# A change to a kernel

A Trainium2 kernel in Tile. Each change is traced through the code before it is run; then its result is given, and at the end why.

## The inputs

From the reference program:

~~~python
D_MODEL = 1024
BATCH = 1
SEQ = 1024
DEPTH = 1
N_META = 16
EPS = 1e-6
SSM_D_INNER = 2 * D_MODEL
SSM_HEAD_DIM = 64
SSM_HEADS = SSM_D_INNER // SSM_HEAD_DIM
SSM_GROUPS = 4
SSM_STATE = 128
SSM_CONV = 4
SSM_CHUNK = 128
SSM_CONV_DIM = SSM_D_INNER + 2 * SSM_GROUPS * SSM_STATE
MLA_HEADS = 8
MLA_Q_LORA = D_MODEL // 2
MLA_KV_LORA = D_MODEL // 4
MLA_NOPE = 128
MLA_ROPE = 64
MLA_V = 128
ROPE_THETA = 10000.0
Q_BLOCK = 128
D_FF = 4 * D_MODEL
IN_SPLITS = [SSM_D_INNER, SSM_CONV_DIM, SSM_HEADS, MLA_Q_LORA, MLA_KV_LORA, MLA_ROPE, D_MODEL, D_MODEL]
IN_DIM = sum(IN_SPLITS)
kernel_name = "hybrid_ssd_mla_meta_block"
_first_inputs = setup_inputs
~~~

The reference program's inputs, by name, type and shape:

~~~text
x: float32 [1, 1024, 1024]
meta_tokens: float32 [16, 1024]
norm_mix_w: float32 [1, 1024]
w_in: float32 [1, 1024, 8032]
conv_w: float32 [1, 4, 3072]
conv_b: float32 [1, 3072]
dt_bias: float32 [1, 32]
a_log: float32 [1, 32]
d_skip: float32 [1, 32]
ssm_norm_w: float32 [1, 2048]
q_norm_w: float32 [1, 512]
kv_norm_w: float32 [1, 256]
w_uq: float32 [1, 512, 1536]
w_ukv: float32 [1, 256, 2048]
w_branch_ssm: float32 [1, 2048, 1024]
w_branch_mla: float32 [1, 1024, 1024]
w_out: float32 [1, 1024, 1024]
norm_mlp_w: float32 [1, 1024]
w_mlp_up: float32 [1, 1024, 4096]
w_mlp_down: float32 [1, 4096, 1024]
final_norm_w: float32 [1024]
~~~

## The kernel

This version passes the check below. Parts that the changes do not touch are left out, as marked.

~~~python
from contextlib import ExitStack
import numpy as np
import concourse.bass as bass
import concourse.tile as tile
from concourse import mybir
from concourse._compat import with_exitstack
from concourse.masks import make_identity
F32 = mybir.dt.float32
F32R = mybir.dt.float32r
AF = mybir.ActivationFunctionType
ALU = mybir.AluOpType
AX = mybir.AxisListType
PSUM = bass.MemoryType.PSUM
DRAM = bass.MemoryType.DRAM
P = 128
D = 1024
S = 1024
NM = 16
L = S + NM
NT = S // P
KD = D // P
EPS = 1e-6
XBC, DT0, CQ, CKV, KR, GATE = 2048, 5120, 5152, 5664, 5920, 5984
HEADS, NG, HPG = 32, 4, 8
QH, NOPE, ROPE, DV = 8, 128, 64, 128
SCALE = float((NOPE + ROPE) ** -0.5)
DFF = 4096
CH3 = [(0, 348), (348, 346), (694, 346)]
CH2 = [(0, 512), (512, 512)]
TILES = [(NM, 0)] + [(P, NM + P * i) for i in range(NT)]
@with_exitstack
def hybrid_block(ctx: ExitStack, tc: tile.TileContext, a: dict, stop: str = ""):
    nc = tc.nc
    pe, act, dve, pool, sp = nc.tensor, nc.scalar, nc.vector, nc.gpsimd, nc.sync
    def f(ap):
        return ap.bitcast(F32)
    const = ctx.enter_context(tc.tile_pool(name="const", bufs=1))
    dram = ctx.enter_context(tc.tile_pool(name="dram", bufs=1, space=DRAM))
    stage = ctx.enter_context(tc.tile_pool(name="stage", bufs=3))
    whl = ctx.enter_context(tc.tile_pool(name="whl", bufs=4))
    ident = const.tile([P, P], F32, name="ident")
    make_identity(nc, ident)
    nhalf = const.tile([P, 9], F32, name="nhalf")
    pool.memset(nhalf, -0.5)
    d_cq = dram.tile([P, 2, 4, S], F32R, name="d_cq")
    d_ckv = dram.tile([P, 2, 2, L], F32R, name="d_ckv")
    d_kr = dram.tile([P, 2, L], F32R, name="d_kr")
    d_qp = dram.tile([P, QH, S], F32R, name="d_qp")
    d_z = dram.tile([P, 16, S], F32, name="d_z")
    d_g = dram.tile([P, 16, S], F32, name="d_g")
    d_acs = dram.tile([NT * HEADS, P], F32, name="d_acs")
    d_y = dram.tile([P, 2, 16, S], F32R, name="d_y")
    d_o = dram.tile([P, 2, 8, S], F32R, name="d_o")
    d_m = dram.tile([P, 2, 8, S], F32R, name="d_m")
    def split_sbuf(hi, lo, src):
        act.copy(out=hi, in_=src)
        dve.tensor_tensor(out=lo, in0=src, in1=f(hi), op=ALU.subtract)
    def wunit(src, dims, hl_pool=None):
        st = stage.tile([P, 1024], F32, tag="st", name="st")
# ... lines 60 to 62 left out
        if len(src.shape) == 4:
            for k in range(dims[0]):
                sp.dma_start(out=sv[:, k], in_=src[:, k])
        else:
            sp.dma_start(out=sv if len(src.shape) == 3 else st, in_=src)
        w = (hl_pool or whl).tile([P, 2, 1024], F32R, tag="w", name="w")
        split_sbuf(w[:, 0, :], w[:, 1, :], st)
        return [w[:, j, :].rearrange(pat, **kw) for j in (0, 1)]
    def pair_units(w_dram, col, nk=8):
        us = [
            wunit(w_dram[4 * P * q : 4 * P * (q + 1), col : col + 256].rearrange("(k p) c -> p k c", p=P), (4, 256))
            for q in range(nk // 4)
        ]
        return lambda j, k: [u[:, k % 4, j * P : (j + 1) * P] for u in us[k // 4]]
    def single_unit(w_dram, col):
        u = wunit(w_dram[:, col : col + P].rearrange("(k p) c -> p k c", p=P), (8, P))
        return lambda j, k: [v[:, k, :] for v in u]
    def mm(out, l, r, start, stop):
        pe.matmul(out=out, lhsT=l, rhs=r, start=start, stop=stop)
    def mm3(outs, wk, xk, nk):
        for c, o in enumerate(outs):
            for k in range(nk):
                wh, wl = wk(k)
                mm(o, wh, xk(0, k, c), k == 0, False)
                mm(o, wh, xk(1, k, c), False, False)
                mm(o, wl, xk(0, k, c), False, k == nk - 1)
    def split_psum(hi, lo, ps):
        act.copy(out=hi, in_=ps)
        dve.tensor_tensor(out=lo, in0=ps, in1=f(hi), op=ALU.subtract)
    def rstd(pl, ss, n, eps, tag):
        T = ss.shape[0]
        r = pl.tile([P, 1], F32, tag=tag, name=tag)
        dve.tensor_scalar(out=r[:T], in0=ss, scalar1=1.0 / n, scalar2=eps, op0=ALU.mult, op1=ALU.add)
        pool.tensor_tensor(out=r[:T], in0=r[:T], in1=nhalf[:T, 0:1], op=ALU.pow)
        return r[:T]
    rside = tc.using_default_side("right")
    with rside:
        up = ctx.enter_context(ExitStack())
        upool = up.enter_context(tc.tile_pool(name="upool", bufs=1, reuse_waits="tile"))
        uT = upool.tile([P, 2, KD, L], F32R, name="uT")
    ssd = ExitStack()
    sk = ssd.enter_context(tc.tile_pool(name="sk", bufs=1))
    pmm = ssd.enter_context(tc.tile_pool(name="pmm", bufs=3, space=PSUM))
    pc = ssd.enter_context(tc.tile_pool(name="pc", bufs=5, space=PSUM))
    dtv = sk.tile([P, 9, HEADS], F32, name="dtv")
    wdec = sk.tile([P, 9, HEADS], F32, name="wdec")
    acs = sk.tile([P, 9, HEADS], F32, name="acs")
    eacs = sk.tile([P, 9, HEADS], F32, name="eacs")
    cdec = sk.tile([P, 9, HEADS], F32, name="cdec")
    tri = sk.tile([P, P], F32, name="tri")
    ones = sk.tile([P, P], F32, name="ones")
    dskip = sk.tile([P, HEADS], F32, name="dskip")
    cw = sk.tile([P, 24, 4], F32, name="cw")
    cb = sk.tile([P, 24], F32, name="cb")
    pool.memset(ones, 1.0)
    dtr = sk.tile([P, 9, HEADS], F32, name="dtr")
    krr = sk.tile([P, 9, ROPE], F32, name="krr")
    alog = sk.tile([P, HEADS], F32, name="alog")
    rope_c = sk.tile([P, 9, 32], F32, name="rope_c")
    rope_s = sk.tile([P, 9, 32], F32, name="rope_s")
    pool.memset(krr, 0.0)
    pool.memset(dtr, 0.0)
    xsp = ssd.enter_context(tc.tile_pool(name="xsp", bufs=4, reuse_waits="tile"))
    sd1 = ssd.enter_context(tc.tile_pool(name="sd1", bufs=1, reuse_waits="tile"))
    gtp = ssd.enter_context(tc.tile_pool(name="gtp", bufs=3, reuse_waits="tile"))
    raws = [sd1.tile([P, L + 3], F32, name=f"raw{j}") for j in range(2)]
    def normed(pl, dst, src, w, n, T, tag):
        ss = pl.tile([P, 1], F32, tag="ss" + tag, name="ss")
        act.activation(out=dst, in_=src, func=AF.Square, accum_out=ss[:T])
        r = rstd(pl, ss[:T], n, EPS, "r" + tag)
        dve.scalar_tensor_tensor(out=dst, in0=src, scalar=r, in1=w[:T], op0=ALU.mult, op1=ALU.mult)
    with ExitStack() as pa:
        ap1 = pa.enter_context(tc.tile_pool(name="ap1", bufs=1))
        ap2 = pa.enter_context(tc.tile_pool(name="ap2", bufs=2))
        mixw = ap1.tile([P, D], F32, name="mixw")
        kvw = ap1.tile([P, 256], F32, name="kvw")
        dtb = ap1.tile([P, HEADS], F32, name="dtb")
        t1w = ap1.tile([P, KD, 2, 352], F32R, name="t1w")
        def load_x(i):
            T, off = TILES[i]
            xt = ap2.tile([P, D], F32, tag="xt", name="xt", bufs=4)
            sp.dma_start(out=xt[:T], in_=a["meta"] if i == 0 else a["x"][off - NM : off - NM + T, :])
            return xt
        xts = {i: load_x(i) for i in range(2)}
        sp.dma_start(out=mixw, in_=a["mix_w"].partition_broadcast(P))
        for i in range(2, 4):
            xts[i] = load_x(i)
        for k0, n in ((0, 3), (3, 3), (6, 2)):
            st = stage.tile([P, 1024], F32, tag="st", name="st")
            v = st[:, : 320 * n].rearrange("p (k c) -> p k c", c=320)
            rows = a["w_in"][k0 * P : (k0 + n) * P, CKV : CKV + 320]
            sp.dma_start(out=v, in_=rows.rearrange("(k p) c -> p k c", p=P))
            split_sbuf(t1w[:, k0 : k0 + n, 0, :320], t1w[:, k0 : k0 + n, 1, :320], v)
        st = stage.tile([P, 1024], F32, tag="st", name="st")
        v = st[:, :256].rearrange("p (k c) -> p k c", k=KD)
        sp.dma_start(out=v, in_=a["w_in"][:, DT0 : DT0 + HEADS].rearrange("(k p) c -> p k c", p=P))
        split_sbuf(t1w[:, :, 0, 320:], t1w[:, :, 1, 320:], v)
        sp.dma_start(out=kvw, in_=a["kv_w"].partition_broadcast(P))
        sp.dma_start(out=dtb, in_=a["dt_bias"].partition_broadcast(P))
        sp.dma_start(out=alog, in_=a["a_log"].partition_broadcast(P))
        first_pair = pair_units(a["w_in"], XBC)
        sp.dma_start(out=tri, in_=a["tri"])
        sp.dma_start(out=dskip, in_=a["d_skip"].partition_broadcast(P))
        sp.dma_start(out=cw, in_=a["conv_w"])
        sp.dma_start(out=cb, in_=a["conv_b"])
        sp.dma_start(out=rope_c, in_=a["rope_c"])
        sp.dma_start(out=rope_s, in_=a["rope_s"])
        dve.tensor_scalar(out=cw, in0=cw, scalar1=0.5, scalar2=None, op0=ALU.mult)
        dve.tensor_scalar(out=cb, in0=cb, scalar1=0.5, scalar2=None, op0=ALU.mult)
        def transposed_u(i):
            T, off = TILES[i]
            xt = xts.pop(i)
            if i + 4 < 9:
                xts[i + 4] = load_x(i + 4)
            xn = ap2.tile([P, D], F32, tag="xn", name="xn")
            normed(ap2, xn[:T], xt[:T], mixw, D, T, "x")
            for h in range(2):
                tp = pc.tile([P, 4, P], F32, tag="c", name="tp")
                for j in range(4):
                    k = 4 * h + j
                    pe.transpose(out=tp[:, j, :T], in_=xn[:T, k * P : (k + 1) * P], identity=ident[:T, :T])
                ks = slice(4 * h, 4 * h + 4)
                split_psum(uT[:, 0, ks, off : off + T], uT[:, 1, ks, off : off + T], tp[:, :, :T])
        def keys_and_dt(i):
            T, off = TILES[i]
            pb = pc.tile([P, 512], F32, tag="c", name="pb")
            for k in range(KD):
                uh, ul = (uT[:, j, k, off : off + T] for j in (0, 1))
                for w, us in ((0, uh), (1, uh), (0, ul)):
                    first, last = k == 0 and us is uh and w == 0, k == KD - 1 and us is ul
                    mm(pb[:T, :352], us, t1w[:, k, w, :], first, last)
            dve.tensor_copy(out=krr[:T, i, :], in_=pb[:T, 256:320])
            dve.tensor_tensor(out=dtr[:T, i, :], in0=pb[:T, 320:352], in1=dtb[:T], op=ALU.add)
            ckn = ap2.tile([P, 256], F32, tag="ckn", name="ckn", bufs=1)
            normed(ap2, ckn[:T], pb[:T, :256], kvw, 256, T, "k")
            tp = pc.tile([P, 4, P], F32, tag="c", name="tp")
            for k in range(2):
                pe.transpose(out=tp[:, k, :T], in_=ckn[:T, k * P : (k + 1) * P], identity=ident[:T, :T])
            ckT = ap2.tile([P, 2, 2, P], F32R, tag="ckT", name="ckT", bufs=1)
            split_psum(ckT[:, 0, :, :T], ckT[:, 1, :, :T], tp[:, :2, :T])
            pool.dma_start(out=d_ckv[:, :, :, off : off + T], in_=ckT[:, :, :, :T])
        transposed_u(0)
        for i in range(9):
            if i < 8:
                transposed_u(i + 1)
            keys_and_dt(i)
    def steps_and_rotary_keys():
        with ExitStack() as pa:
            ap1 = pa.enter_context(tc.tile_pool(name="ap3", bufs=1, reuse_waits="tile"))
            def tmp9(tag):
                return ap1.tile([P, 9, HEADS], F32, tag=tag, name=tag)
            e, s, s2, q = (tmp9(t) for t in ("sp_e", "sp_s", "sp_s2", "sp_q"))
            dve.scalar_tensor_tensor(out=e, in0=dtr, scalar=-1.0, in1=dtr, op0=ALU.mult, op1=ALU.min)
            act.activation(out=e, in_=e, func=AF.Exp)
            dve.tensor_scalar(out=s, in0=e, scalar1=2.0, scalar2=None, op0=ALU.add)
            dve.reciprocal(out=s, in_=s)
            dve.tensor_tensor(out=s, in0=s, in1=e, op=ALU.mult)
            dve.tensor_tensor(out=s2, in0=s, in1=s, op=ALU.mult)
            dve.tensor_scalar(out=q, in0=s2, scalar1=1.0 / 15, scalar2=None, op0=ALU.mult)
            for n in (13, 11, 9, 7, 5, 3):
                dve.scalar_tensor_tensor(out=q, in0=q, scalar=1.0 / n, in1=s2, op0=ALU.add, op1=ALU.mult)
            dve.scalar_tensor_tensor(out=q, in0=q, scalar=1.0, in1=s, op0=ALU.add, op1=ALU.mult)
            dve.tensor_scalar(out=e, in0=dtr, scalar1=0.0, scalar2=None, op0=ALU.max)
            dve.scalar_tensor_tensor(out=dtv, in0=q, scalar=2.0, in1=e, op0=ALU.mult, op1=ALU.add)
            act.activation(out=alog, in_=alog, func=AF.Exp)
            dta = tmp9("sp_s")
            dve.scalar_tensor_tensor(
                out=dta, in0=dtv, scalar=-1.0, in1=alog[:, None, :].to_broadcast([P, 9, HEADS]), op0=ALU.mult, op1=ALU.mult
            )
            pt = pc.tile([P, 2, 256], F32, tag="c", name="pt")
            real = dta[:, 1:, :].rearrange("p c h -> p (c h)")
            pe.matmul(out=pt[:, 0, :], lhsT=tri, rhs=real, start=True, stop=True)
            pe.matmul(out=pt[:, 1, :], lhsT=ones, rhs=real, start=True, stop=True)
            pm = pc.tile([P, 2, HEADS], F32, tag="c", name="pm")
            pe.matmul(out=pm[:, 0, :], lhsT=tri[:NM, :], rhs=dta[:NM, 0, :], start=True, stop=True)
            pe.matmul(out=pm[:, 1, :], lhsT=ones[:NM, :], rhs=dta[:NM, 0, :], start=True, stop=True)
            ptv = pt.rearrange("p q (c h) -> p q c h", h=HEADS)
            dve.tensor_copy(out=acs[:, 1:, :], in_=ptv[:, 0])
            dve.tensor_copy(out=acs[:, 0, :], in_=pm[:, 0, :])
            act.activation(out=cdec[:, 1:, :], in_=ptv[:, 1], func=AF.Exp)
            act.activation(out=cdec[:, 0, :], in_=pm[:, 1, :], func=AF.Exp)
            dve.tensor_tensor(out=wdec[:, 1:, :], in0=ptv[:, 1], in1=acs[:, 1:, :], op=ALU.subtract)
            dve.tensor_tensor(out=wdec[:, 0, :], in0=pm[:, 1, :], in1=acs[:, 0, :], op=ALU.subtract)
            act.activation(out=wdec, in_=wdec, func=AF.Exp)
            dve.tensor_tensor(out=wdec, in0=wdec, in1=dtv, op=ALU.mult)
            act.activation(out=eacs, in_=acs, func=AF.Exp)
            pt = pc.tile([P, 2, P], F32, tag="c", name="pt2")
            for j in range(2):
                pe.transpose(out=pt[:, j, :], in_=acs[:, 1 + 4 * j : 5 + 4 * j, :].rearrange("p c h -> p (c h)"), identity=ident)
            acsT = ap1.tile([P, 2, P], F32, name="acsT")
            dve.tensor_copy(out=acsT, in_=pt)
            sp.dma_start(out=d_acs.rearrange("(j r) l -> r j l", j=2), in_=acsT)
            def t32(tag):
                return ap1.tile([P, 9, 32], F32, tag=tag, name=tag)
            kro = ap1.tile([P, 9, ROPE], F32, name="kro")
            x1, x2 = krr[:, :, :32], krr[:, :, 32:]
            w1, w2 = t32("kr1"), t32("kr2")
            dve.tensor_tensor(out=w1, in0=x1, in1=rope_c, op=ALU.mult)
            dve.tensor_tensor(out=w2, in0=x2, in1=rope_s, op=ALU.mult)
            dve.tensor_tensor(out=kro[:, :, :32], in0=w1, in1=w2, op=ALU.subtract)
            dve.tensor_tensor(out=w1, in0=x2, in1=rope_c, op=ALU.mult)
            dve.tensor_tensor(out=w2, in0=x1, in1=rope_s, op=ALU.mult)
            dve.tensor_tensor(out=kro[:, :, 32:], in0=w1, in1=w2, op=ALU.add)
            krd = ap1.tile([P, 9, 2, 2, ROPE], F32R, name="krd")
            for d in range(2):
                split_sbuf(krd[:, :, 0, d, :], krd[:, :, 1, d, :], kro)
            krT = ap1.tile([P, 2, L], F32R, name="krT")
            for j in range(2):
                for lo, hi in ((0, 1), (1, 5), (5, 9)):
                    pt = pc.tile([P, 512], F32, tag="c", name="pk")
                    o0, n = TILES[lo][1], 0
                    for i in range(lo, hi):
# ... lines 275 to 278 left out
                        n += T
                    act.copy(out=krT[:, j, o0 : o0 + n], in_=pt[:, :n])
            pool.dma_start(out=d_kr, in_=krT)
    def compressed_queries():
        with ExitStack() as pa:
            ap1 = pa.enter_context(tc.tile_pool(name="ap4", bufs=1, reuse_waits="tile"))
            ap2 = pa.enter_context(tc.tile_pool(name="ap5", bufs=1, reuse_waits="tile"))
            qw = ap1.tile([P, 512], F32, name="qw")
            sp.dma_start(out=qw, in_=a["q_w"].partition_broadcast(P))
            cqw = ap1.tile([P, KD, 2, 512], F32R, name="cqw")
            for j in range(4):
                st = stage.tile([P, 1024], F32, tag="st", name="st")
# ... lines 291 to 293 left out
                split_sbuf(cqw[:, 2 * j : 2 * j + 2, 0, :], cqw[:, 2 * j : 2 * j + 2, 1, :], v)
            uq = a["w_uq"].rearrange("(k p) (h c) -> p k h c", p=P, c=NOPE + ROPE)
            wr = [wunit(uq[:, :, h0 : h0 + 4, NOPE:], (4, 4, ROPE)) for h0 in (0, 4)]
            for i in range(NT):
                ts = slice(NM + P * i, NM + P * (i + 1))
                pq = pc.tile([P, 512], F32, tag="c", name="pq")
                for k in range(KD):
                    for j, w in ((0, 0), (0, 1), (1, 0)):
                        mm(pq, uT[:, j, k, ts], cqw[:, k, w, :], k == 0 and (j, w) == (0, 0), k == KD - 1 and j == 1)
                cqn = ap2.tile([P, 512], F32, tag="cqn", name="cqn")
                normed(ap2, cqn, pq, qw, 512, P, "q")
                tp = pc.tile([P, 4, P], F32, tag="c", name="tp")
                for k in range(4):
                    pe.transpose(out=tp[:, k, :], in_=cqn[:, k * P : (k + 1) * P], identity=ident)
                cqT = ap2.tile([P, 2, 4, P], F32R, tag="cqT", name="cqT")
                split_psum(cqT[:, 0], cqT[:, 1], tp)
                pool.dma_start(out=d_cq[:, :, :, P * i : P * (i + 1)], in_=cqT)
                pr = pc.tile([P, 512], F32, tag="c", name="pr")
                for q in range(2):
                    o = pr[:, 256 * q : 256 * (q + 1)]
                    for k in range(4):
                        for j, w in ((0, 0), (0, 1), (1, 0)):
                            v = wr[q][w][:, k].rearrange("p h c -> p (h c)")
                            mm(o, cqT[:, j, k, :], v, k == 0 and (j, w) == (0, 0), k == 3 and j == 1)
                v = pr.rearrange("p (h c) -> p h c", c=ROPE)
                x1, x2 = v[:, :, :32], v[:, :, 32:]
                cc = rope_c[:, i + 1, None, :].to_broadcast([P, QH, 32])
                sn = rope_s[:, i + 1, None, :].to_broadcast([P, QH, 32])
                qr = ap2.tile([P, QH, ROPE], F32, tag="qr", name="qr")
                for o, op, x, y in ((0, ALU.subtract, x1, x2), (32, ALU.add, x2, x1)):
                    t = [ap2.tile([P, QH, 32], F32, tag=f"rt{n}", name="rt") for n in range(2)]
# ... lines 325 to 327 left out
                qs = ap2.tile([P, QH, 2, ROPE], F32R, tag="qs", name="qs")
                split_sbuf(qs[:, :, 0, :], qs[:, :, 1, :], qr)
                qT = ap2.tile([P, QH, P], F32R, tag="qT", name="qT")
                for q in range(2):
                    pt = pc.tile([P, 4, P], F32, tag="c", name="pqt")
                    for h in range(4):
                        pe.transpose(out=pt[:, h], in_=f(qs[:, 4 * q + h]).rearrange("p j c -> p (j c)"), identity=ident)
                    act.copy(out=qT[:, 4 * q : 4 * q + 4, :], in_=pt)
                pool.dma_start(out=d_qp[:, :, P * i : P * (i + 1)], in_=qT)
    for r in raws:
        dve.memset(r[:, :3], 0.0)
    nraw = [0]
    def u3(h, k, c):
        o, n = CH3[c]
        return uT[:, h, k, o : o + n]
    def u2(h, k, c):
        o, n = CH2[c]
        return uT[:, h, k, NM + o : NM + o + n]
    def conv_tile(ct, wk):
        ps = [pmm.tile([P, 512], F32, tag="mm", name="px") for _ in CH3]
# ... lines 348 to 350 left out
        for p, (o, n) in zip(ps, CH3):
            act.copy(out=raw[:, 3 + o : 3 + o + n], in_=p[:, :n])
        xs = xpool.tile([P, L], F32, tag="xs", name="xs")
        dve.tensor_scalar(
            out=xs, in0=raw[:, 3:], scalar1=cw[:, ct, 3:4], scalar2=cb[:, ct : ct + 1], op0=ALU.mult, op1=ALU.add
        )
        for k in range(3):
            dve.scalar_tensor_tensor(
                out=xs, in0=raw[:, k : k + L], scalar=cw[:, ct, k : k + 1], in1=xs, op0=ALU.mult, op1=ALU.add
            )
        act.activation(out=raw[:, 3:], in_=xs, func=AF.Tanh)
        dve.scalar_tensor_tensor(out=xs, in0=raw[:, 3:], scalar=1.0, in1=xs, op0=ALU.add, op1=ALU.mult)
        return xs
    def conv_x(g, first=None):
        xs = []
        for j in range(2):
            ws = first if first and j == 0 else pair_units(a["w_in"], XBC + 512 * g + 256 * j)
            for t in range(2):
                xs.append(conv_tile(4 * g + 2 * j + t, lambda k: ws(t, k)))
        return xs
    def conv_bc(g):
        xs = []
        for j in range(2):
            ws = single_unit(a["w_in"], XBC + 2048 + 512 * j + P * g)
            xs.append(conv_tile(16 + 4 * j + g, lambda k: ws(0, k)))
        return xs
    def gate_pair(col, ft, dst, silu):
        ws = pair_units(a["w_in"], col)
        for t in range(2):
            ps = [pmm.tile([P, 512], F32, tag="mm", name="pg") for _ in CH2]
            mm3(ps, lambda k: ws(t, k), u2, KD)
            for p, (o, n) in zip(ps, CH2):
                gt = gtp.tile([P, 512], F32, tag="gt", name="gt")
                act.activation(out=gt, in_=p, func=AF.Tanh, scale=0.5)
                if silu:
                    dve.scalar_tensor_tensor(out=gt, in0=gt, scalar=1.0, in1=p, op0=ALU.add, op1=ALU.mult)
                sp.dma_start(out=dst[:, ft + t, o : o + n], in_=gt)
    def heads(ap):
        return ap.rearrange("p (h q) -> p h q", q=64)
    def core_group(g, xs):
        hs = slice(HPG * g, HPG * (g + 1))
        def over(t, i, T):
            return t[:T, i, hs].unsqueeze(2).to_broadcast([T, HPG, 64])
        wrow = sd2.tile([P, 512], F32, tag="wrow", name="wrow", bufs=1)
        sp.dma_start(out=wrow, in_=a["ssm_w"][512 * g : 512 * (g + 1)].partition_broadcast(P))
        prev = None
        for i in range(9):
            T, off = TILES[i]
            cols = slice(off, off + T)
            px = pc.tile([P, 512], F32, tag="c", name="px")
            for t in range(4):
                pe.transpose(out=px[:T, t * P : (t + 1) * P], in_=xs[t][:, cols], identity=ident)
            pb = pc.tile([P, 2, P], F32, tag="c", name="pb")
# ... lines 404 to 407 left out
            if i < 8:
                bt = sd2.tile([P, P], F32, tag="bt", name="bt")
                act.copy(out=bt[:T], in_=pb[:T, 0, :])
                xw = sd2.tile([P, 512], F32, tag="xw", name="xw")
                dve.tensor_tensor(out=heads(xw[:T]), in0=xh, in1=over(wdec, i, T), op=ALU.mult)
            if i:
                c = i - 1
                cm = sd2.tile([P, P], F32, tag="cm", name="cm")
                dve.tensor_tensor(out=cm, in0=pb[:, 1, :], in1=tri, op=ALU.mult)
                xd = sd2.tile([P, 512], F32, tag="xd", name="xd")
                dve.tensor_tensor(out=heads(xd), in0=xh, in1=over(dtv, i, T), op=ALU.mult)
                y = sd2.tile([P, 512], F32, tag="y", name="y")
                dve.tensor_tensor(
                    out=heads(y), in0=xh, in1=dskip[:, hs].unsqueeze(2).to_broadcast([P, HPG, 64]), op=ALU.mult
                )
                m = sd2.tile([P, HPG, P], F32, tag="m", name="m")
                row = d_acs[HEADS * c + HPG * g : HEADS * c + HPG * (g + 1)].rearrange("h l -> (h l)")
                sp.dma_start(out=m.rearrange("p h l -> p (h l)"), in_=row.partition_broadcast(P))
                for h in range(HPG):
                    dve.tensor_scalar(
                        out=m[:, h, :],
                        in0=m[:, h, :],
                        scalar1=acs[:, i, HPG * g + h : HPG * g + h + 1],
                        scalar2=0.0,
                        op0=ALU.subtract,
                        op1=ALU.min,
                    )
                act.activation(out=m, in_=m, func=AF.Exp)
                dve.tensor_tensor(out=m, in0=m, in1=cm[:, None, :].to_broadcast([P, HPG, P]), op=ALU.mult)
                po = pc.tile([P, 512], F32, tag="c", name="po")
                pe.matmul(out=po, lhsT=xs[5][:, cols], rhs=prev, start=True, stop=True)
                pd = pc.tile([P, 512], F32, tag="c", name="pd")
                for h in range(HPG):
                    pe.matmul(
                        out=pd[:, 64 * h : 64 * (h + 1)], lhsT=m[:, h, :], rhs=xd[:, 64 * h : 64 * (h + 1)], start=True, stop=True
                    )
            if i < 8:
                pst = pc.tile([P, 512], F32, tag="c", name="pst")
                pe.matmul(out=pst, lhsT=bt[:T], rhs=xw[:T], start=True, stop=True)
                nxt = sd2.tile([P, 512], F32, tag="prev", name="prev")
                if i:
                    pool.tensor_tensor(out=heads(nxt), in0=heads(prev), in1=over(cdec, i, P), op=ALU.mult)
                    dve.tensor_tensor(out=nxt, in0=nxt, in1=pst, op=ALU.add)
                else:
                    dve.tensor_copy(out=nxt, in_=pst)
            if i:
                y2 = sd2.tile([P, 512], F32, tag="y2", name="y2", bufs=1)
                dve.tensor_tensor(out=heads(y2), in0=heads(po), in1=over(eacs, i, P), op=ALU.mult)
                dve.tensor_tensor(out=y, in0=y, in1=y2, op=ALU.add)
                dve.tensor_tensor(out=y, in0=y, in1=pd, op=ALU.add)
                sz = sd2.tile([P, 4, P], F32, tag="sz", name="sz")
                sp.dma_start(out=sz, in_=d_z[:, 4 * g : 4 * g + 4, P * c : P * (c + 1)])
                pz = pc.tile([P, 512], F32, tag="c", name="pz")
# ... lines 461 to 465 left out
                ss = sd2.tile([P, 1], F32, tag="ssy", name="ssy")
                act.activation(out=y2, in_=y, func=AF.Square, accum_out=ss)
                r = rstd(sd2, ss, 512, 4.0 * EPS, "ry")
                dve.scalar_tensor_tensor(out=y, in0=y, scalar=r, in1=wrow, op0=ALU.mult, op1=ALU.mult)
                py = pc.tile([P, 4, P], F32, tag="c", name="py")
                for t in range(4):
                    pe.transpose(out=py[:, t, :], in_=y[:, t * P : (t + 1) * P], identity=ident)
                yT = sd2.tile([P, 2, 4, P], F32R, tag="yT", name="yT", bufs=1)
                split_psum(yT[:, 0], yT[:, 1], py)
                pool.dma_start(out=d_y[:, :, 4 * g : 4 * g + 4, P * c : P * (c + 1)], in_=yT)
            prev = nxt
    def z_group(g):
        for j in range(2):
            gate_pair(512 * g + 256 * j, 4 * g + 2 * j, d_z, True)
    def z_group(g):
        for j in range(2):
            gate_pair(512 * g + 256 * j, 4 * g + 2 * j, d_z, True)
    def gate_tiles(j0, j1):
        for j in range(j0, j1):
            gate_pair(GATE + 256 * j, 2 * j, d_g, False)
    xpools = [xsp]
    compressed_queries()
    xs = conv_x(0, first_pair)
    z_group(0)
    z_group(1)
    steps_and_rotary_keys()
    xpools.append(ssd.enter_context(tc.tile_pool(name="xsp2", bufs=4, reuse_waits="tile")))
    sd2 = ssd.enter_context(tc.tile_pool(name="sd2", bufs=2, reuse_waits="tile"))
    xs += conv_bc(0)
    fill = ((0, 1), (1, 2), (2, 5), (5, 8))
    for g in range(NG):
        core_group(g, xs)
        if g + 2 < NG:
            z_group(g + 2)
        gate_tiles(*fill[g])
        if g + 1 < NG:
            xs = conv_x(g + 1) + conv_bc(g + 1)
    ssd.close()
    up.close()
    if stop == "D":
        return
    with ExitStack() as at:
        a1 = at.enter_context(tc.tile_pool(name="at1", bufs=1, reuse_waits="tile"))
        a2 = at.enter_context(tc.tile_pool(name="at2", bufs=2, reuse_waits="tile"))
        psc = at.enter_context(tc.tile_pool(name="psc", bufs=2, space=PSUM, reuse_waits="tile"))
        pst = at.enter_context(tc.tile_pool(name="pst", bufs=3, space=PSUM, reuse_waits="tile"))
        pso = at.enter_context(tc.tile_pool(name="pso", bufs=1, space=PSUM, reuse_waits="tile"))
        ckv = a1.tile([P, 2, 2, L], F32R, name="ckv")
        kr = a1.tile([P, 2, L], F32R, name="kr")
        cq = a1.tile([P, 2, 4, S], F32R, name="cq")
        causal = a1.tile([P, L], F32, name="causal")
        pool.dma_start(out=cq, in_=d_cq)
        pool.dma_start(out=ckv, in_=d_ckv)
        pool.dma_start(out=kr, in_=d_kr)
        pool.memset(causal[:, : L - P], 0.0)
        sp.dma_start(out=causal[:, L - P :], in_=a["causal"])
        uq = a["w_uq"].rearrange("(k p) (h c) -> p k h c", p=P, c=NOPE + ROPE)
        ukv = a["w_ukv"].rearrange("(k p) (h c) -> p k h c", p=P, c=NOPE + DV)
        def pbank(name):
            return pst.tile([P, 512], F32, tag="t", name=name)
        def values(wu, hh):
            vt = a1.tile([P, 2, 9, 2 * DV], F32R, tag="vt", name="vt")
            for i, (T, off) in enumerate(TILES):
                ps = pbank("pv")
                out = ps[:T, : 2 * DV]
                for k in range(2):
                    w = [u[:, k, hh : hh + 2, :].rearrange("p h c -> p (h c)") for u in wu]
                    xh, xl = (ckv[:, j, k, off : off + T] for j in (0, 1))
                    mm(out, xh, w[0], k == 0, False)
# ... lines 535 to 538 left out
        def head_qk(wq, j, wk, hh):
            qn = a2.tile([P, 2, S], F32R, tag="qn", name="qn")
            for c in range(2):
                ps = pbank("pq")
                mm3([ps], lambda k: [u[:, k, j, :] for u in wq], lambda h, k, _: cq[:, h, k, 512 * c : 512 * (c + 1)], 4)
                cs = slice(512 * c, 512 * (c + 1))
                split_psum(qn[:, 0, cs], qn[:, 1, cs], ps)
            kn = a2.tile([P, 2, L], F32R, tag="kn", name="kn")
            for o, n in CH3:
                ps = pbank("pk")
                mm3([ps[:, :n]], lambda k: [u[:, k, hh, :] for u in wk], lambda h, k, _: ckv[:, h, k, o : o + n], 2)
                split_psum(kn[:, 0, o : o + n], kn[:, 1, o : o + n], ps[:, :n])
            return qn, kn
        def probabilities(i, qn, kn, qpe):
            w = NM + P * (i + 1)
            sc = psc.tile([P, 1024], F32, tag="sc", name="sc")
            o = 248 if i == 3 else 0
            parts = [(sc[:, o : o + min(w, 1024)], 0, min(w, 1024))]
            if w > 1024:
                parts.append((pbank("sx")[:, : w - 1024], 1024, w - 1024))
            chunks = []
            for ap, k0, n in parts:
                cut = 264 if i == 3 else 512
                chunks += [(ap[:, q : min(q + cut, n)], k0 + q, min(cut, n - q)) for q in range(0, n, cut)]
            ts = slice(P * i, P * (i + 1))
            steps = [(qn[:, 0, ts], kn, 0), (qn[:, 0, ts], kn, 1), (qn[:, 1, ts], kn, 0), (qpe[:, ts], kr, 0), (qpe[:, ts], kr, 1)]
            for n, (q, ks, j) in enumerate(steps):
                for ap, k0, kw in chunks:
                    mm(ap, q, ks[:, j, k0 : k0 + kw], n == 0, n == len(steps) - 1)
            nm = a2.tile([P, 2], F32, tag="nm", name="nm")
            sm = a2.tile([P, 2], F32, tag="sm", name="sm")
            pr = a2.tile([P, L], F32, tag="pr", name="pr", bufs=4)
            for n, (ap, k0, kw) in enumerate(parts):
                dve.tensor_tensor_reduce(
                    out=pr[:, k0 : k0 + kw],
                    in0=ap,
                    in1=causal[:, L - w + k0 : L - w + k0 + kw],
                    scale=-SCALE,
                    scalar=nm[:, n - 1 : n] if n else 3e38,
                    op0=ALU.add,
                    op1=ALU.min,
                    accum_out=nm[:, n : n + 1],
                )
            n = len(parts) - 1
            act.activation(
                out=pr[:, :w], in_=pr[:, :w], func=AF.Exp, bias=nm[:, n : n + 1], scale=-1.0, accum_out=sm[:, 0:1]
            )
            dve.reciprocal(out=sm[:, 1:2], in_=sm[:, 0:1])
            dve.tensor_scalar(out=pr[:, :w], in0=pr[:, :w], scalar1=sm[:, 1:2], scalar2=None, op0=ALU.mult)
            return pr
        def weighted_values(h, b, prs, vt, hv):
            out = pso.tile([P, 256], F32, tag="o", name="po")
            vs = slice(DV * hv, DV * (hv + 1))
            for g in [[-1]] + [[kt, kt + 1] for kt in range(0, 2 * b + 2, 2)]:
                T = P if g[0] >= 0 else NM
                pt, pieces, n = pbank("pp"), [], 0
                for kt in g:
                    c0 = NM + P * kt if kt >= 0 else 0
                    i0 = max(2 * b, kt)
                    pieces.append((kt, n, P * (i0 - 2 * b)))
                    for i in range(i0, 2 * b + 2):
                        pe.transpose(out=pt[:T, n : n + P], in_=prs[i - 2 * b][:, c0 : c0 + T], identity=ident)
                        n += P
                pT = a2.tile([P, 2, 512], F32R, tag="pT", name="pT", bufs=3)
                split_psum(pT[:T, 0, :n], pT[:T, 1, :n], pt[:T, :n])
                for kt, p0, q0 in pieces:
                    ps = slice(p0, p0 + 256 - q0)
                    vh, vl = (vt[:T, z, kt + 1, vs] for z in (0, 1))
                    mm(out[:, q0:], vh, pT[:T, 0, ps], kt < 0, False)
                    mm(out[:, q0:], vh, pT[:T, 1, ps], False, False)
                    mm(out[:, q0:], vl, pT[:T, 0, ps], False, kt == 2 * b + 1)
            oT = a2.tile([P, 2, 256], F32R, tag="oT", name="oT", bufs=1)
            split_psum(oT[:, 0], oT[:, 1], out)
            pool.dma_start(out=d_o[:, :, h, 256 * b : 256 * (b + 1)], in_=oT)
        shared = {}
        def project(h):
            if h % 4 == 0:
                shared["wk"] = wunit(ukv[:, :, h : h + 4, :NOPE], (2, 4, NOPE))
                shared["wv"] = wunit(ukv[:, :, h : h + 4, NOPE:], (2, 4, DV))
            if h % 2 == 0:
                shared["wq"] = wunit(uq[:, :, h : h + 2, :NOPE], (4, 2, NOPE))
            return head_qk(shared["wq"], h % 2, shared["wk"], h % 4)
        heads_in = {0: project(0)}
        waiting = None
        for h in range(QH):
            qk = heads_in.pop(h)
            qpe = a2.tile([P, S], F32R, tag="qpe", name="qpe")
            pool.dma_start(out=qpe, in_=d_qp[:, h, :])
            for b in range(4):
                prs = [probabilities(i, *qk, qpe) for i in (2 * b, 2 * b + 1)]
# ... lines 629 to 638 left out
    hp = ctx.enter_context(tc.tile_pool(name="hp", bufs=1, reuse_waits="tile"))
    pq = ctx.enter_context(tc.tile_pool(name="pq", bufs=4, space=PSUM, reuse_waits="tile"))
    pf = ctx.enter_context(tc.tile_pool(name="pf", bufs=4, space=PSUM, reuse_waits="tile"))
    res = [hp.tile([P, 4, D], F32, name="res0")]
    with ExitStack() as br:
        with tc.using_default_side("right"):
            mt_pool = br.enter_context(tc.tile_pool(name="mt", bufs=4, reuse_waits="tile"))
            m2 = br.enter_context(tc.tile_pool(name="m2", bufs=2, reuse_waits="tile"))
            ring_stack = br.enter_context(ExitStack())
            ring = ring_stack.enter_context(tc.tile_pool(name="ring", bufs=3, reuse_waits="tile"))
        def mix_half(t):
            cs = slice(512 * t, 512 * (t + 1))
            xs = []
            for src, k0 in ((d_y, 0), (d_y, 8), (d_o, 0)):
                r = ring.tile([P, 2, 8, 512], F32R, tag="ring", name="ring")
                pool.dma_start(out=r, in_=src[:, :, k0 : k0 + 8, cs])
                xs.append(r)
            for m in range(0, 8, 2):
                outs = []
                for w, ys in ((a["w_bs"], xs[:2]), (a["w_bm"], xs[2:])):
                    ps = [pq.tile([P, 512], F32, tag="q", name="pbr") for _ in range(2)]
# ... lines 660 to 672 left out
                for jm in range(2):
                    gs = []
                    for b in range(2):
                        g = m2.tile([P, 512], F32, tag=f"g{b}", name="g")
                        sp.dma_start(out=g, in_=d_g[:, 8 * b + m + jm, cs])
                        dve.scalar_tensor_tensor(out=g, in0=g, scalar=1.0, in1=outs[b][jm], op0=ALU.add, op1=ALU.mult)
                        gs.append(g)
                    pool.tensor_tensor(out=gs[0], in0=gs[0], in1=gs[1], op=ALU.add)
                    mx = m2.tile([P, 2, 512], F32R, tag="mix", name="mix", bufs=1)
                    act.activation(out=mx[:, 0], in_=gs[0], func=AF.Copy, scale=0.5)
                    dve.scalar_tensor_tensor(out=mx[:, 1], in0=gs[0], scalar=0.5, in1=f(mx[:, 0]), op0=ALU.mult, op1=ALU.subtract)
                    pool.dma_start(out=d_m[:, :, m + jm, cs], in_=mx)
        def out_half(t):
            mts = []
            for i in range(4 * t, 4 * t + 4):
                mt = mt_pool.tile([P, 2, 8, P], F32R, tag="mt", name="mt")
                pool.dma_start(out=mt, in_=d_m[:, :, :, P * i : P * (i + 1)])
                mts.append(mt)
            for c in range(2):
                cs = slice(512 * c, 512 * (c + 1))
                ps = [pf.tile([P, 512], F32, tag="f", name="pout") for _ in range(4)]
# ... lines 694 to 710 left out
        hp1 = ctx.enter_context(tc.tile_pool(name="hp1", bufs=1, reuse_waits="tile"))
        res.append(hp1.tile([P, 4, D], F32, name="res1"))
        out_half(1)
    if stop == "F":
        d_h = dram.tile([P, NT, D], F32, name="d_h")
# ... lines 716 to 718 left out
    vp = ctx.enter_context(tc.tile_pool(name="vp", bufs=1, reuse_waits="tile"))
    wup = ctx.enter_context(tc.tile_pool(name="wup", bufs=2, reuse_waits="tile"))
    hidp = ctx.enter_context(tc.tile_pool(name="hidp", bufs=4, reuse_waits="tile"))
    ep = ctx.enter_context(tc.tile_pool(name="ep", bufs=2, reuse_waits="tile"))
    vT = [vp.tile([P, 2, KD, 512], F32R, name=f"vT{t}") for t in range(2)]
    row = vp.tile([P, D], F32, name="row")
    sp.dma_start(out=row, in_=a["mlp_w"].partition_broadcast(P))
    def scaled_rows(i):
        v = ep.tile([P, D], F32, tag="v", name="v", bufs=1)
        ss = ep.tile([P, 1], F32, tag="ss", name="ss")
        act.activation(out=v, in_=res[i // 4][:, i % 4, :], func=AF.Square, accum_out=ss)
        r = rstd(ep, ss, D, EPS, "rv")
        dve.scalar_tensor_tensor(out=v, in0=res[i // 4][:, i % 4, :], scalar=r, in1=row, op0=ALU.mult, op1=ALU.mult)
        return v
    for i in range(NT):
        v = scaled_rows(i)
        for h in range(2):
            tp = pf.tile([P, 4, P], F32, tag="f", name="tpv")
# ... lines 737 to 741 left out
    def up_pair(ft):
# ... lines 743 to 747 left out
        for t in range(2):
            ps = [pq.tile([P, 512], F32, tag="q", name="pu") for _ in range(2)]
            mm3(ps, lambda k: [u[:, k % 4, t * P : (t + 1) * P] for u in us[k // 4]], lambda h, k, c: vT[c][:, h, k, :], KD)
            hid = hidp.tile([P, 2, S], F32R, tag="hid", name="hid")
            for c, p in enumerate(ps):
                cs = slice(512 * c, 512 * (c + 1))
                r = ep.tile([P, 512], F32, tag="r", name="r")
# ... lines 755 to 760 left out
    for b in range(DFF // 512):
        hids = up_pair(4 * b) + up_pair(4 * b + 2)
        wd = [wunit(a["w_down"][P * (4 * b + k) : P * (4 * b + k + 1), :], (2, 512)) for k in range(4)]
        for i in range(NT):
            ps = [pf.tile([P, 512], F32, tag="f", name="pdn") for _ in range(2)]
# ... lines 766 to 780 left out
    def by_tile(t):
        o = np.zeros((P, 9, 32), np.float32)
        for i, (T, off) in enumerate(TILES):
            o[:T, i] = t[off : off + T]
        return o
    i = np.arange(P)
    return {
        "rope_c": by_tile(np.cos(ang)),
        "rope_s": by_tile(np.sin(ang)),
# ... lines 790 to 793 left out
    def n(name):
        v = np.ascontiguousarray(inputs[name])
        return v[0] if v.shape[0] == 1 else v
    def cols(v):
        return np.ascontiguousarray(v.reshape(v.shape[:-1] + (v.shape[-1] // P, P)).T)
# ... lines 799 to 822 left out
def kernel(**inputs):
# ... lines 824 to 827 left out
    for name, v in arrays(inputs).items():
        maps[f"in_{name}"] = v
        aps[name] = nc.dram_tensor(f"in_{name}", v.shape, mybir.dt.from_np(v.dtype), kind="ExternalInput").ap()
    aps["out"] = nc.dram_tensor("out_0", (S, D), F32, kind="ExternalOutput").ap()
# ... lines 832 to 836 left out
~~~

## The check

Each version is built for the chip and then run in the instruction-level simulator with its race detector on. The run must end, and the outputs must be finite and agree with the reference within bounds. A version can fail by a data race, a semaphore race, a deadlock, NaN or inf, wrong values, a read of memory that it has not written, or a refusal by the build. The simulator fills memory that was never written with NaN and refuses most reads of bytes that still belong to an earlier tile. Tile gives a tile its slot at its first write; tiles of one tag take their slots in the order in which the code first writes them, while other ready work may be reordered; a deadlock over slots is found when the kernel is built. The race detector takes semaphore waits and drains, with what follows from them, as order. Queue order serves between TensorE's matmuls and transposes, except in the row-tile case below; on another engine it does not order a compute instruction's write after an earlier compute instruction's read, whatever the distance. It also counts as data races, when nothing orders them, two engines on one PSUM bank and 32-partition quadrant, reads included; two matmuls from different row tiles of one tiling mode into one bank and quadrant; and two Pool instructions in which different Q7 cores both read or both write the same 16 partitions, the cores being counted from each operand's start partition. A wait on an engine's compute instruction covers its earlier compute instructions. Most reads of SBUF or PSUM bytes last written under another tensor's name are refused, padding included.

## Change 1, to the kernel above

~~~diff
--- before.py
+++ after.py
@@ -25,6 +25,7 @@
 QH, NOPE, ROPE, DV = 8, 128, 64, 128
 SCALE = float((NOPE + ROPE) ** -0.5)
 DFF = 4096
+ACT_HEADS = 2
 CH3 = [(0, 348), (348, 346), (694, 346)]
 CH2 = [(0, 512), (512, 512)]
 TILES = [(NM, 0)] + [(P, NM + P * i) for i in range(NT)]
@@ -107,6 +108,7 @@
     dtv = sk.tile([P, 9, HEADS], F32, name="dtv")
     wdec = sk.tile([P, 9, HEADS], F32, name="wdec")
     acs = sk.tile([P, 9, HEADS], F32, name="acs")
+    nacs = sk.tile([P, 9, HEADS], F32, name="nacs")
     eacs = sk.tile([P, 9, HEADS], F32, name="eacs")
     cdec = sk.tile([P, 9, HEADS], F32, name="cdec")
     tri = sk.tile([P, P], F32, name="tri")
@@ -115,17 +117,19 @@
     cw = sk.tile([P, 24, 4], F32, name="cw")
     cb = sk.tile([P, 24], F32, name="cb")
     pool.memset(ones, 1.0)
-    dtr = sk.tile([P, 9, HEADS], F32, name="dtr")
-    krr = sk.tile([P, 9, ROPE], F32, name="krr")
-    alog = sk.tile([P, HEADS], F32, name="alog")
-    rope_c = sk.tile([P, 9, 32], F32, name="rope_c")
-    rope_s = sk.tile([P, 9, 32], F32, name="rope_s")
-    pool.memset(krr, 0.0)
-    pool.memset(dtr, 0.0)
     xsp = ssd.enter_context(tc.tile_pool(name="xsp", bufs=4, reuse_waits="tile"))
     sd1 = ssd.enter_context(tc.tile_pool(name="sd1", bufs=1, reuse_waits="tile"))
     gtp = ssd.enter_context(tc.tile_pool(name="gtp", bufs=3, reuse_waits="tile"))
     raws = [sd1.tile([P, L + 3], F32, name=f"raw{j}") for j in range(2)]
+    early_stack = ssd.enter_context(ExitStack())
+    early = early_stack.enter_context(tc.tile_pool(name="early", bufs=1))
+    dtr = early.tile([P, 9, HEADS], F32, name="dtr")
+    krr = early.tile([P, 9, ROPE], F32, name="krr")
+    alog = early.tile([P, HEADS], F32, name="alog")
+    rope_c = early.tile([P, 9, 32], F32, name="rope_c")
+    rope_s = early.tile([P, 9, 32], F32, name="rope_s")
+    pool.memset(krr, 0.0)
+    pool.memset(dtr, 0.0)
     def normed(pl, dst, src, w, n, T, tag):
         ss = pl.tile([P, 1], F32, tag="ss" + tag, name="ss")
         act.activation(out=dst, in_=src, func=AF.Square, accum_out=ss[:T])
@@ -140,13 +144,12 @@
         t1w = ap1.tile([P, KD, 2, 352], F32R, name="t1w")
         def load_x(i):
             T, off = TILES[i]
-            xt = ap2.tile([P, D], F32, tag="xt", name="xt", bufs=4)
+            xt = ap2.tile([P, D], F32, tag="xt", name="xt", bufs=3)
             sp.dma_start(out=xt[:T], in_=a["meta"] if i == 0 else a["x"][off - NM : off - NM + T, :])
             return xt
         xts = {i: load_x(i) for i in range(2)}
         sp.dma_start(out=mixw, in_=a["mix_w"].partition_broadcast(P))
-        for i in range(2, 4):
-            xts[i] = load_x(i)
+        xts[2] = load_x(2)
         for k0, n in ((0, 3), (3, 3), (6, 2)):
             st = stage.tile([P, 1024], F32, tag="st", name="st")
             v = st[:, : 320 * n].rearrange("p (k c) -> p k c", c=320)
@@ -172,8 +175,8 @@
         def transposed_u(i):
             T, off = TILES[i]
             xt = xts.pop(i)
-            if i + 4 < 9:
-                xts[i + 4] = load_x(i + 4)
+            if i + 3 < 9:
+                xts[i + 3] = load_x(i + 3)
             xn = ap2.tile([P, D], F32, tag="xn", name="xn")
             normed(ap2, xn[:T], xt[:T], mixw, D, T, "x")
             for h in range(2):
@@ -226,9 +229,7 @@
             dve.scalar_tensor_tensor(out=dtv, in0=q, scalar=2.0, in1=e, op0=ALU.mult, op1=ALU.add)
             act.activation(out=alog, in_=alog, func=AF.Exp)
             dta = tmp9("sp_s")
-            dve.scalar_tensor_tensor(
-                out=dta, in0=dtv, scalar=-1.0, in1=alog[:, None, :].to_broadcast([P, 9, HEADS]), op0=ALU.mult, op1=ALU.mult
-            )
+            dve.tensor_tensor(out=dta, in0=dtv, in1=alog[:, None, :].to_broadcast([P, 9, HEADS]), op=ALU.mult)
             pt = pc.tile([P, 2, 256], F32, tag="c", name="pt")
             real = dta[:, 1:, :].rearrange("p c h -> p (c h)")
             pe.matmul(out=pt[:, 0, :], lhsT=tri, rhs=real, start=True, stop=True)
@@ -239,13 +240,14 @@
             ptv = pt.rearrange("p q (c h) -> p q c h", h=HEADS)
             dve.tensor_copy(out=acs[:, 1:, :], in_=ptv[:, 0])
             dve.tensor_copy(out=acs[:, 0, :], in_=pm[:, 0, :])
-            act.activation(out=cdec[:, 1:, :], in_=ptv[:, 1], func=AF.Exp)
-            act.activation(out=cdec[:, 0, :], in_=pm[:, 1, :], func=AF.Exp)
+            act.activation(out=cdec[:, 1:, :], in_=ptv[:, 1], func=AF.Exp, scale=-1.0)
+            act.activation(out=cdec[:, 0, :], in_=pm[:, 1, :], func=AF.Exp, scale=-1.0)
             dve.tensor_tensor(out=wdec[:, 1:, :], in0=ptv[:, 1], in1=acs[:, 1:, :], op=ALU.subtract)
             dve.tensor_tensor(out=wdec[:, 0, :], in0=pm[:, 1, :], in1=acs[:, 0, :], op=ALU.subtract)
-            act.activation(out=wdec, in_=wdec, func=AF.Exp)
+            act.activation(out=wdec, in_=wdec, func=AF.Exp, scale=-1.0)
             dve.tensor_tensor(out=wdec, in0=wdec, in1=dtv, op=ALU.mult)
-            act.activation(out=eacs, in_=acs, func=AF.Exp)
+            act.activation(out=eacs, in_=acs, func=AF.Exp, scale=-1.0)
+            dve.tensor_scalar(out=nacs, in0=acs, scalar1=-1.0, scalar2=None, op0=ALU.mult)
             pt = pc.tile([P, 2, P], F32, tag="c", name="pt2")
             for j in range(2):
                 pe.transpose(out=pt[:, j, :], in_=acs[:, 1 + 4 * j : 5 + 4 * j, :].rearrange("p c h -> p (c h)"), identity=ident)
@@ -424,15 +426,14 @@
                 row = d_acs[HEADS * c + HPG * g : HEADS * c + HPG * (g + 1)].rearrange("h l -> (h l)")
                 sp.dma_start(out=m.rearrange("p h l -> p (h l)"), in_=row.partition_broadcast(P))
                 for h in range(HPG):
-                    dve.tensor_scalar(
-                        out=m[:, h, :],
-                        in0=m[:, h, :],
-                        scalar1=acs[:, i, HPG * g + h : HPG * g + h + 1],
-                        scalar2=0.0,
-                        op0=ALU.subtract,
-                        op1=ALU.min,
-                    )
-                act.activation(out=m, in_=m, func=AF.Exp)
+                    hh = slice(HPG * g + h, HPG * g + h + 1)
+                    if h < ACT_HEADS:
+                        act.activation(out=m[:, h, :], in_=m[:, h, :], func=AF.Relu, bias=nacs[:, i, hh])
+                    else:
+                        dve.tensor_scalar(
+                            out=m[:, h, :], in0=m[:, h, :], scalar1=nacs[:, i, hh], scalar2=0.0, op0=ALU.add, op1=ALU.max
+                        )
+                act.activation(out=m, in_=m, func=AF.Exp, scale=-1.0)
                 dve.tensor_tensor(out=m, in0=m, in1=cm[:, None, :].to_broadcast([P, HPG, P]), op=ALU.mult)
                 po = pc.tile([P, 512], F32, tag="c", name="po")
                 pe.matmul(out=po, lhsT=xs[5][:, cols], rhs=prev, start=True, stop=True)
@@ -489,6 +490,7 @@
     z_group(0)
     z_group(1)
     steps_and_rotary_keys()
+    early_stack.close()
     xpools.append(ssd.enter_context(tc.tile_pool(name="xsp2", bufs=4, reuse_waits="tile")))
     sd2 = ssd.enter_context(tc.tile_pool(name="sd2", bufs=2, reuse_waits="tile"))
     xs += conv_bc(0)
~~~

### Trace

1. The hunks in order.
 - `ACT_HEADS = 2` is a new constant.
 - `nacs` [128, 9, 32] F32 is a new tile in `sk`.
 - `dtr`, `krr`, `alog`, `rope_c`, `rope_s` and the two memsets move from `sk` to a new pool `early`, opened after `gtp`.
 - Tag `xt` goes from 4 slots to 3. The preload becomes tiles 0, 1, 2, and the lookahead becomes `i + 3`.
 - `dta` loses its factor -1.0.
 - `cdec`, `wdec` and `eacs` take `scale=-1.0` in their Exp. `nacs` is written from `acs`.
 - In `core_group`, heads 0 and 1 use ScalarE Relu with a bias, heads 2 to 7 use VectorE add and max, and the Exp takes `scale=-1.0`.
 - `early_stack.close()` comes before `xsp2` opens.

2. Signs. Let B be the old cumulative sum, which is negative. With `dta = dtv * exp(alog)`, `acs` now holds -B, and `ptv[:, 1]` holds the negated total.
 - `cdec` = exp(-1 · (-total)), the old value.
 - `wdec`: the difference is (-total) - (-B), and Exp with scale -1 gives exp(total - B), as before.
 - `eacs` = exp(B), as before.
 - `nacs` = -acs = B.
 - `d_acs` is transposed from `acs`, so it holds -B by column.

 In `core_group` the old value was exp(min(B[l] - B[s], 0)). The new value is max(-B[l] + B[s], 0) = -min(B[l] - B[s], 0), and Exp with scale -1 returns the old number. Is the ScalarE half the same? Relu(1·m + nacs) is that same max. The Trainium skill's ScalarE page gives func(scale·in + bias) as one fused multiply-add, so the rounding agrees as well. Values and signs match for all eight heads.

3. Does any printed reader of `acs` keep the old sign? The printed readers are the `wdec` subtraction, `eacs`, `nacs` and the transposes into `acsT`, all covered above. The old `scalar1=acs[...]` in the head loop is gone. Lines 404 to 407 and 461 to 465 of `core_group` are left out, so nothing is claimed about them.

4. Who writes `nacs` before it is read? `dve.tensor_scalar(out=nacs, in0=acs, ...)` covers all 9·32 columns on 128 partitions. `acs[:, 1:, :]` comes from `ptv[:, 0]` and `acs[:, 0, :]` from `pm[:, 0, :]`. Both are matmul outputs with M = 128, since `tri[:NM, :]` has 128 columns, so every partition is written. `core_group` reads i = 1 to 8, and the column slice for g = 3, h = 7 is 31:32, in range.

5. Legality of the new operands. `nacs[:, i, hh]` is [128, 1] F32 in SBUF, which serves as a per-partition bias and as a VectorE scalar operand. `m[:, h, :]` is SBUF. The `dta` product has two SBUF inputs, both starting at partition 0, so the quadrant hazard does not arise. Relu is filler in every activation table set, so no set is missing it.

6. Ordering around `m`. The DMA writes all of `m`; ScalarE then rewrites `m[:, 0:2, :]` and VectorE rewrites `m[:, 2:8, :]`, on disjoint bytes. Next, the ScalarE Exp rewrites the whole tile. Is the second ScalarE access in place after the two Relus unordered? Tile tracks RAW, WAR and WAW through the tile's accesses and derives the waits itself, same engine included. The Exp therefore depends on both Relus and on six VectorE instructions. The bias read depends on the VectorE write of `nacs`. No PSUM bank is touched by the new instructions, and no manual semaphore is involved.

7. Tag `xt` with three slots. Preload: tiles 0, 1, 2 in slots 0, 1, 2. `transposed_u(0)` calls `load_x(3)` before `normed` reads tile 0, and tile 3 needs slot 0. Is that a cycle? The load waits on the SP queue for the release of tile 0. That release needs `normed` of tile 0, which needs `xt` 0 and `mixw`, both issued on SP earlier. So do the weight loads: `t1w`, `first_pair`, `cw` and `rope_c` all precede `load_x(3)`. In the middle, `transposed_u(4)` loads tile 7 into slot 1, freed by tile 4's own `normed`. Last, `transposed_u(5)` loads tile 8 into slot 2, after tile 5. At i = 6, i + 3 = 9 stops. Every `xts.pop(i)` finds its key: 0 to 2 preloaded, 3 to 8 loaded three calls earlier. Nothing before the release sits behind the waiting DMA.

8. Pool nesting. `early` is on top of `gtp`. `ap1`/`ap2`, `ap4`/`ap5` and `ap3` open and close above it, then it closes, then `xsp2` and `sd2` open. The order is last in, first out. Later, `ssd.close()` meets an already emptied stack.

9. Is an `early` tile used after its close? `rope_c` and `rope_s` are read in `compressed_queries` and `steps_and_rotary_keys`; `krr`, `dtr` and `alog` are last read in the latter. Both calls precede the close, and the printed lines of `core_group` name none of these. `xsp2` and `sd2` carry `reuse_waits="tile"`. `xsp2` takes bytes of a closed pool that itself lacks it, as `ap4` does with `ap1`, so the taker's setting carries the waits on the old readers. First writes: `krr` and `dtr` are memset whole before partial copies such as `krr[:T, i, :]` with T = 16, and Tile orders Pool before VectorE here.

10. Space, in bytes per partition. Below the phase pools: `const` about 640, `stage` 12288, `whl` 32768, `uT` 66560, `sk` with `nacs` about 8576, `xsp` 16640, `sd1` about 8448, `gtp` 6144, `early` 5888; together about 157952.
 - First phase: `ap1` 27776, `ap2` with three `xt` about 23808, giving about 209536. The passing version has 1152 less below and 4096 more in `xt`: about 212480.
 - `compressed_queries`: `ap4` 34816, `ap5` 18432 and two small tiles (64 to 256), at most 211456. The left-out lines there show no tile.

 The limit is about 212992. The grown phase stays about 1 KiB under a peak that already built, so the 1152 of `nacs` fits. In the `core_group` phase the base falls by 5888 - 1152 = 4736.

11. Non-finite values? The Exp arguments of `m` are at most 0. Rows of chunk 0 beyond 16 have `acs` equal to the total, up to rounding, so `wdec` there is about exp(0). Nothing grows.

12. Forecast: a pass is expected. The riskiest new access is the reuse of the `early` bytes by `xsp2`; it is closed by `early_stack.close()` standing after the last reader, with `reuse_waits="tile"` on the taker. Next is the mixed ScalarE and VectorE rewriting of `m`, closed by Tile's tracking and the disjoint head slices. The remaining doubt is the narrow space margin and the unseen lines.

Verdict before the run: it passes the check (chance of passing: 90 in 100).

### Result

The version passed the check.

## Why change 1 passed

A near version produced NaN or inf:

~~~text
NonfiniteError: dt.float32@m_2718_set:[[1024, 128], [1, 128]]_acted has 5973 nonfinite elements, 36.456298828125%
~~~

From that version to this one (the hunks that bear on the fault; 6 others are left out):

~~~diff
--- before.py
+++ after.py
@@ -207,5 +210,4 @@
                 transposed_u(i + 1)
             keys_and_dt(i)
-    nacs = acs
     def steps_and_rotary_keys():
         with ExitStack() as pa:
@@ -228,7 +230,5 @@
             act.activation(out=alog, in_=alog, func=AF.Exp)
             dta = tmp9("sp_s")
-            dve.scalar_tensor_tensor(
-                out=dta, in0=dtv, scalar=-1.0, in1=alog[:, None, :].to_broadcast([P, 9, HEADS]), op0=ALU.mult, op1=ALU.mult
-            )
+            dve.tensor_tensor(out=dta, in0=dtv, in1=alog[:, None, :].to_broadcast([P, 9, HEADS]), op=ALU.mult)
             pt = pc.tile([P, 2, 256], F32, tag="c", name="pt")
             real = dta[:, 1:, :].rearrange("p c h -> p (c h)")
@@ -241,15 +241,15 @@
             dve.tensor_copy(out=acs[:, 1:, :], in_=ptv[:, 0])
             dve.tensor_copy(out=acs[:, 0, :], in_=pm[:, 0, :])
-            act.activation(out=cdec[:, 1:, :], in_=ptv[:, 1], func=AF.Exp)
-            act.activation(out=cdec[:, 0, :], in_=pm[:, 1, :], func=AF.Exp)
+            act.activation(out=cdec[:, 1:, :], in_=ptv[:, 1], func=AF.Exp, scale=-1.0)
+            act.activation(out=cdec[:, 0, :], in_=pm[:, 1, :], func=AF.Exp, scale=-1.0)
             dve.tensor_tensor(out=wdec[:, 1:, :], in0=ptv[:, 1], in1=acs[:, 1:, :], op=ALU.subtract)
             dve.tensor_tensor(out=wdec[:, 0, :], in0=pm[:, 1, :], in1=acs[:, 0, :], op=ALU.subtract)
-            act.activation(out=wdec, in_=wdec, func=AF.Exp)
+            act.activation(out=wdec, in_=wdec, func=AF.Exp, scale=-1.0)
             dve.tensor_tensor(out=wdec, in0=wdec, in1=dtv, op=ALU.mult)
-            act.activation(out=eacs, in_=acs, func=AF.Exp)
+            act.activation(out=eacs, in_=acs, func=AF.Exp, scale=-1.0)
+            dve.tensor_scalar(out=nacs, in0=acs, scalar1=-1.0, scalar2=None, op0=ALU.mult)
             pt = pc.tile([P, 2, P], F32, tag="c", name="pt2")
             for j in range(2):
                 pe.transpose(out=pt[:, j, :], in_=acs[:, 1 + 4 * j : 5 + 4 * j, :].rearrange("p c h -> p (c h)"), identity=ident)
-            dve.tensor_scalar(out=nacs, in0=acs, scalar1=-1.0, scalar2=None, op0=ALU.mult)
             acsT = ap1.tile([P, 2, P], F32, name="acsT")
             dve.tensor_copy(out=acsT, in_=pt)
@@ -427,9 +427,13 @@
                 sp.dma_start(out=m.rearrange("p h l -> p (h l)"), in_=row.partition_broadcast(P))
                 for h in range(HPG):
-                    hh = HPG * g + h
-                    act.activation(out=m[:, h, :], in_=m[:, h, :], func=AF.Exp, bias=nacs[:, i, hh : hh + 1])
-                dve.scalar_tensor_tensor(
-                    out=m, in0=m, scalar=1.0, in1=cm[:, None, :].to_broadcast([P, HPG, P]), op0=ALU.min, op1=ALU.mult
-                )
+                    hh = slice(HPG * g + h, HPG * g + h + 1)
+                    if h < ACT_HEADS:
+                        act.activation(out=m[:, h, :], in_=m[:, h, :], func=AF.Relu, bias=nacs[:, i, hh])
+                    else:
+                        dve.tensor_scalar(
+                            out=m[:, h, :], in0=m[:, h, :], scalar1=nacs[:, i, hh], scalar2=0.0, op0=ALU.add, op1=ALU.max
+                        )
+                act.activation(out=m, in_=m, func=AF.Exp, scale=-1.0)
+                dve.tensor_tensor(out=m, in0=m, in1=cm[:, None, :].to_broadcast([P, HPG, P]), op=ALU.mult)
                 po = pc.tile([P, 512], F32, tag="c", name="po")
                 pe.matmul(out=po, lhsT=xs[5][:, cols], rhs=prev, start=True, stop=True)
~~~

The place most easily broken is the decay matrix `m`. With B for the old negative cumulative sum, entries whose column l comes before row s have B[l] - B[s] positive and possibly large. `cm`, built with `tri`, discards them only after the Exp.

The near version took `act.activation(out=m[:, h, :], ..., func=AF.Exp, bias=nacs[:, i, hh : hh + 1])`. There `nacs = acs` was negated in place after the transposes, so Exp received B[l] - B[s] with no bound. The clamp `scalar=1.0 ... op0=ALU.min` came only afterwards.

The message fits. Its access, step 1024 over 128 partitions and 128 columns, is one `m[:, h, :]`. Of 16384 elements 5973 are nonfinite, 36.456 percent, below the 8128 that lie on one side of the diagonal. Overflow to inf is the likely form. The later min would have turned inf into 1, but the run is refused at the written tile; the effect on a chip is not run.

This version clamps first. `func=AF.Relu` for heads 0 and 1, and `op0=ALU.add, op1=ALU.max` with 0.0 for heads 2 to 7, leave max(B[s] - B[l], 0). Then `func=AF.Exp, scale=-1.0` gives at most 1. The starting kernel was protected likewise by `op1=ALU.min` with 0.0 before its Exp.

The rule comes from the message: a nonfinite result of a ScalarE activation fails, even if masked later.

The trace in hindsight. The forecast was right. Step 2 decided it, by deriving the clamped exponent for both engine halves; step 11 stated the bound, "The Exp arguments of `m` are at most 0". Step 12 ranked the reuse of the `early` bytes as the riskiest access, while the near run shows the clamp before Exp as the sensitive place.



Step 3 left lines 404 to 407 and 461 to 465 open. Step 9 rested on a reading of `reuse_waits="tile"` that no printed text defines, and step 10 on unseen lines and slot padding. The result settles, for the build and simulator, that the space fits, that three `xt` slots do not deadlock, and that the reuse of the `early` bytes raises no race.

To carry over. When a change moves a clamp or flips a sign around an Exp whose unwanted entries are masked afterwards, check that the exponent is bounded before the Exp itself, because this check refuses a nonfinite result of the Exp even where a later min and mask would hide it.
